# A change to a kernel

A Trainium2 kernel in raw Bass. Each change is traced through the code before it is run; then its result is given, and at the end why.

## The inputs

From the reference program:

~~~python
D_MODEL = 1024
BATCH = 1
SEQ = 256
DEPTH = 2
DEC_BATCH = 8
DEC_SEQ = 1
PAST_LEN = 2048
PAGE_SIZE = 128
N_AB_LAYERS = (DEPTH + 1) // 2
N_C_LAYERS = DEPTH // 2
CHUNK = 64
GLA_HEADS = 4
GLA_DK = D_MODEL // 2 // GLA_HEADS
GLA_DV = D_MODEL // GLA_HEADS
GLA_KEY = GLA_HEADS * GLA_DK
GLA_VAL = GLA_HEADS * GLA_DV
GLA_RANK = 16
GLA_NORMALIZER = 16.0
SSD_INNER = D_MODEL
SSD_HEADDIM = 64
SSD_HEADS = SSD_INNER // SSD_HEADDIM
SSD_STATE = 128
SSD_GROUPS = 2
SSD_CONV = 4
SSD_CONV_DIM = SSD_INNER + 2 * SSD_GROUPS * SSD_STATE
HG_EXPAND = 128
HG_HEADS = D_MODEL // HG_EXPAND
HG_F = HG_HEADS * HG_EXPAND
HG_I = D_MODEL
HG_DI = HG_I // HG_HEADS
N_EXPERTS = 16
N_GROUPS = 4
EXPERTS_PER_GROUP = N_EXPERTS // N_GROUPS
TOP_K = 2
D_FF_EXPERT = 512
ALPHA = (2 * DEPTH) ** 0.25
BETA = (8 * DEPTH) ** -0.25
EPS = 1e-5
AB_SPLITS = (GLA_KEY, GLA_KEY, GLA_VAL, GLA_VAL, GLA_RANK, SSD_INNER, SSD_CONV_DIM, SSD_HEADS)
AB_IN = sum(AB_SPLITS)
C_IN = sum(C_SPLITS)
~~~

The reference program's inputs, by name, type and shape:

~~~text
x_prompt: float32 [1, 256, 1024]
x_sample: float32 [8, 1, 1024]
state_gla: float32 [1, 8, 4, 128, 256]
state_ssd: float32 [1, 8, 16, 128, 64]
state_conv: float32 [1, 8, 3, 1536]
state_hgrn: float32 [1, 8, 8, 128, 128]
w_in_ab: float32 [1, 1024, 5664]
w_gk2: float32 [1, 16, 512]
b_gk2: float32 [1, 512]
gla_norm_w: float32 [1, 256]
conv_w: float32 [1, 4, 1536]
conv_b: float32 [1, 1536]
dt_bias: float32 [1, 16]
a_log: float32 [1, 16]
d_skip: float32 [1, 16]
ssd_norm_w: float32 [1, 1024]
w_out_ab: float32 [1, 2048, 1024]
w_in_c: float32 [1, 1024, 4096]
lower_bounds: float32 [2, 1024]
hg_norm_w: float32 [1, 128]
w_out_c: float32 [1, 1024, 1024]
router_w: float32 [1024, 16]
router_bias: float32 [16]
w_gate: float32 [2, 16, 1024, 512]
w_up: float32 [2, 16, 1024, 512]
w_down: float32 [2, 16, 512, 1024]
ln1_w: float32 [2, 1024]
ln1_b: float32 [2, 1024]
ln2_w: float32 [2, 1024]
ln2_b: float32 [2, 1024]
~~~

## The kernel

This version passes the check below. Parts that the changes do not touch are left out, as marked.

~~~python
import itertools
from contextlib import ExitStack
import concourse.bass as bass
from concourse import mybir
F32 = mybir.dt.float32
ALU = mybir.AluOpType
ACT = mybir.ActivationFunctionType
AX = mybir.AxisListType.X
P = 128
D = 1024
DC = D // P
NP = 256
# ... lines 13 to 21 left out
E_N, E_G, E_K, FF = 16, 4, 2, 512
# ... lines 23 to 26 left out
QUADS = E_N // E_G
ROWS = P // E_G
DCAP = NB // 2
PCAP = ROWS - DCAP
# ... lines 31 to 33 left out
BIG = 1.0e30
# ... lines 35 to 41 left out
C_POINTS = [12] + [(DC * 12 + sum(C_FEED) * h + at) // DC
                   for h in range(8) for at in (sum(C_FEED[:4]), sum(C_FEED[:7]), sum(C_FEED))]
ROUTER_W = 32
VEC_N = V_N + DC * ROUTER_W + E_N + 8
# ... lines 46 to 57 left out
AB_POINTS = [AB_GLA] + [(DC * AB_GLA + HEAD_POINTS[2] * h + at) // DC for h in range(4) for at in HEAD_POINTS]
# ... lines 59 to 69 left out
def trunk_program(nc, ins, outs):
# ... lines 71 to 78 left out
    with ExitStack() as ctx:
        def sb(name, shape, dt=F32):
            return ctx.enter_context(nc.sbuf_tensor(name, shape, dt))
        sems = {}
        def sem(name):
            if name not in sems:
                sems[name] = ctx.enter_context(nc.semaphore(name))
            return sems[name]
        bank = [ctx.enter_context(nc.psum_tensor(f"bank{i}", [P, 512], F32)) for i in range(8)]
        ring = sb("ring", [P, SLOTS, SLOT_W])
        xT = sb("xT", [P, DC, T])
        A = sb("A", [P, AB_CHUNKS, T])
        W = sb("W", [P, 10880])
        ident = sb("ident", [P, P])
        ones = sb("ones", [P, P])
        mean_ones = sb("mean_ones", [P, P])
        causal = sb("causal", [P, P])
        restart = sb("restart", [P, NP])
        vecs = sb("vecs", [P, VEC_N])
        cols = vecs[:, 0:V_N]
        router = vecs[:, V_N:V_N + DC * ROUTER_W].rearrange("p (c e) -> p c e", e=ROUTER_W)
        rbias = vecs[:, V_N + DC * ROUTER_W:V_N + DC * ROUTER_W + E_N]
        dskip = vecs[:, V_N + DC * ROUTER_W + E_N:VEC_N]
        small = sb("small", [16, 4])
        lbc = sb("lbc", [P, 3, 8])
        score = sb("score", [P, 3, E_N])
# ... lines 105 to 111 stand in the diff
        iota = sb("iota", [P, ROWS])
        over = sb("over", [P, 1], mybir.dt.int32)
        eps_col = sb("eps_col", [P, 1])
        spread = sb("spread", [P, 3072])
        XB = spread[:, :].rearrange("p (b n) -> p b n", n=512)
        def area(base, *shape):
            n = 1
            for s in shape:
                n *= s
            assert base + n <= W.shape[1]
            v = W[:, base:base + n]
            if len(shape) == 2:
                v = v.rearrange("p (a b) -> p a b", a=shape[0])
            if len(shape) == 3:
# ... lines 126 to 160 left out
        MOE_HALVES = 6 * E_N
# ... lines 162 to 176 left out
        def half_index(q, i, half, g):
            return QUAD_HALVES * q + 8 * i + 4 * half + g
        def expert_half(layer, q, i, half, g):
            return home_of(HOMES[layer][half_index(q, i, half, g)]).rearrange("p (c n) -> p c n", c=4)
        def expert_ready(eng, layer, q, i, half):
            n = halves_read(layer, q, i, half) - 1
            eng.wait_ge(sem(f"moe_filled{n % FILLS}"), 64 * (n // FILLS + 1))
        def halves_read(layer, q, i, half):
            return 6 * (QUADS * layer + q) + 2 * i + half + 1
# ... lines 186 to 195 left out
        class Steps:
            def __init__(self, eng, name):
                self.eng, self.sem, self.n = eng, sem(name), 0
            def add(self, ins):
                ins.then_inc(self.sem, 1)
                self.n += 1
            def settle(self):
                self.eng.wait_ge(self.sem, self.n)
            def run(self, ins):
                self.add(ins)
                self.settle()
# ... lines 207 to 217 left out
        BLOCK_PARTS = (slice(0, P), slice(P, T))
# ... lines 219 to 234 left out
        def gathered(eng, affine, i, n):
            eng.wait_ge(sem("gather_ready"), 4 * n + (i + 1))
            for c in (2 * i, 2 * i + 1):
                at = 8 * (n // QUADS) + c
                done = affine(xg[:, c, :, 0:PCAP],
                              gather_bank(i)[:, c % 2 * 8 * PCAP:(c % 2 + 1) * 8 * PCAP].rearrange("p (r s) -> p r s", r=8),
                              cols[:, V_LN1W + at:V_LN1W + at + 1], cols[:, V_LN1B + at:V_LN1B + at + 1])
# ... lines 242 to 247 left out
        def _(sp):
# ... lines 249 to 264 left out
            def fill(n, src):
# ... lines 266 to 272 left out
            def fill_first(src):
                for half in range(2):
                    part = slice(HALF_W * half, HALF_W * (half + 1))
                    sp.dma_start(place_of(AB_IN0)[:, part], src[:, part]).then_inc(
                        sem("slot_filled0" if half else "first_filled"), 16)
# ... lines 278 to 291 left out
            def fill_expert(layer, k):
                q, r = divmod(k, QUAD_HALVES)
                i, r = divmod(r, 8)
                half, g = divmod(r, 4)
# ... lines 296 to 302 left out
                n = halves_read(layer, q, i, half) - 1
                sp.dma_start(home_of(home), src[:, HALF_W * half:HALF_W * (half + 1)]).then_inc(
# ... lines 305 to 310 left out
            def fill_over(layer):
                sp.wait_ge(sem("over_known"), layer + 1)
                flag = sp.value_load(over[0:1, 0:1], min_val=0, max_val=1)
                with sp.If(flag > 0):
                    sp.wait_ge(sem("moe_read"), MOE_HALVES // 4 * (layer + 1))
                    with sp.Fori(0, E_N) as e:
                        sp.wait_ge(sem("over_read"), E_N * layer + e + 1)
                        for i, src in enumerate(expert_views(layer, bass.ds(e, 1))):
                            sp.dma_start(ring[:, i, :], src).then_inc(sem(f"over_filled{i}"), 16)
                    sp.wait_ge(sem("over_read"), E_N * (layer + 1) + 1)
                if layer == 0:
                    with sp.If(flag < 1):
                        for i in range(3):
                            sp.sem_inc(sem(f"over_filled{i}"), 16 * E_N)
# ... lines 325 to 327 left out
            for g in range(11):
                if g:
                    fill(AB_IN0 + g, w_ab[g])
                if g == 1:
                    for i in range(2):
                        fill(GLA_ST0 + i, st_gla[i])
                if g == 2:
                    for i in range(2):
                        fill(SSD_ST0 + i, st_ssd[i])
            for g in range(4):
                fill(AB_OUT0 + g, w_oab[g])
            fill_experts(0)
            fill_over(0)
            for g in range(4):
                if g == 1:
                    sp.wait_ge(sem("norm_roots"), 2)
                fill(c_in(g), w_c[g])
            for i in range(2):
                fill(HG_ST0 + i, st_hgrn[i])
            for g in range(4, 8):
                fill(c_in(g), w_c[g])
            for g in range(2):
                fill(C_OUT0 + g, w_oc[g])
# ... lines 351 to 361 left out
        gkg = sb("gkg", [P, 4, T])
        decx = sb("decx", [P, 8, NB])
        glan_half = sb("glan_half", [P, 2])
# ... lines 365 to 374 left out
        pairs = area(9408, 2, 192)
# ... lines 376 to 404 left out
        hms = sb("hms", [P, 2, 4])
        READ = area(9248, 256)
        def query_columns(h):
            at = 5632 + 256 * (h % 2)
            return W[:, at:at + 258].rearrange("p (i x) -> p i x", x=129)[:, :, 0:P:32]
        def padded_query(h, b):
            at = 5632 + 256 * (h % 2) + 32 * b
            return W[:, at:at + 32]
# ... lines 413 to 426 left out
        def v_spread(layer, h, b):
            if layer == 0:
                return spread[:, 256 * b:256 * (b + 1)]
            at = 1024 * (h % 2) + 128 * b
            return spread[:, at:at + 128]
# ... lines 432 to 463 left out
        s_steps = W[:, 10544:10672]
        s_egd = s_steps.rearrange("p (h b) -> p b h", h=SSD_HEADS)
        dtT_rows = sb("dtT", [P, 3, T])
        dtT = dtT_rows[0:16]
        @block.gpsimd
        def _(pool):
            st = Steps(pool, "pool_steps")
            st.add(pool.memset(ident[:, :], 0.0))
            st.add(pool.memset(ones[:, :], 1.0))
            st.add(pool.memset(mean_ones[:, :], 1.0 / D))
            st.add(pool.memset(causal[:, :], 1.0))
            st.add(pool.memset(strict[:, :], 1.0))
            st.add(pool.memset(eps_col[:, :], EPS))
# ... lines 477 to 483 stand in the diff
            st.settle()
            st.add(pool.tensor_copy(iota[:, 0:PCAP], over_iota[:, 0:PCAP].bitcast(mybir.dt.int32)))
            st.add(pool.memset(iota[:, PCAP:ROWS], -1.0))
            st.add(pool.affine_select(out=ident[:, :], in_=ident[:, :], compare_op=ALU.not_equal, fill=1.0, base=0,
                                      pattern=[[-1, P]], channel_multiplier=1))
            st.add(pool.affine_select(out=causal[:, :], in_=causal[:, :], compare_op=ALU.is_ge, fill=0.0, base=0,
                                      pattern=[[1, P]], channel_multiplier=-1))
            st.add(pool.affine_select(out=strict[:, :], in_=strict[:, :], compare_op=ALU.is_ge, fill=0.0, base=-1,
                                      pattern=[[1, P]], channel_multiplier=-1))
            st.add(pool.memset(restart[:, :].rearrange("p (c t) -> p c t", t=C)[:, :, 0:1], 0.0))
            for i in range(2):
# ... lines 495 to 502 stand in the diff
            st.add(pool.memset(W[:, 5632:6144], 0.0))
            st.add(pool.memset(dtT_rows[:, :, :], 0.0))
            st.settle()
            pool.sem_inc(sem("consts_made"), 1)
            def store_prompt_state(layer, h, dv, dst_p):
                pool.wait_ge(sem("heads_states_ready"), 4 * layer + h + 1)
                pool.dma_start(dst_p[0, 0, h], ST[:, h % 2, NC - 1, 0:dv]).then_inc(
                    sem(f"heads_prompt_state_stored{h % 2}"), 16)
            def prompt_states_stored(heads):
                for i in range(2):
                    pool.wait_ge(sem(f"heads_prompt_state_stored{i}"), 16 * heads // 2)
            def spread_v(layer, h, dv):
                n = 4 * layer + h
# ... lines 516 to 520 left out
                at = 1024 * v_home(layer, h)
                pool.dma_start(spread[:, at:at + NB * dv],
                               v_rows[layer][h:h + 1].rearrange("o b v -> o (b v)").to_broadcast([P, NB * dv])).then_inc(
                    sem(f"heads_dec_spread{v_home(layer, h)}"), 16)
            def gate_head_gla(h):
# ... lines 526 to 530 left out
                st.settle()
# ... lines 532 to 534 left out
                st.settle()
# ... lines 536 to 540 left out
                st.settle()
# ... lines 542 to 559 left out
            def decay_ssd(h):
                g, half = h // 2, h % 2
                if h == 0:
                    pool.wait_ge(sem("steps_spread"), 16)
                slot_ready(pool, SSD_ST0 + half)
                for b in range(HALF * half, HALF * (half + 1)):
                    s = ssd_state(g, b)
                    st.add(pool.tensor_tensor(s, s, s_egd[:, b, 8 * g:8 * g + 8].rearrange("p (h o) -> p h o", o=1)
                                              .to_broadcast([P, 8, 64]), ALU.mult))
                st.settle()
# ... lines 570 to 587 left out
            pool.dma_start(s_steps, step_rows.rearrange("o h a -> o (h a)").to_broadcast([P, NB * SSD_HEADS])
                           ).then_inc(sem("steps_spread"), 16)
            def spread_eg(g):
                for i in range(2):
                    pool.dma_start(s_eg[64 * i:64 * i + 64, :].rearrange("p (j t) -> p j t", t=CS),
                                   eg_rows.rearrange("(g j i) t -> g i j t", g=2, i=2)[g:g + 1, i].to_broadcast([64, 4, CS])
                                   ).then_inc(sem("eg_spread"), 16)
            def spread_g(g):
                pool.dma_start(W[:, 0:2048], g_rows[g:g + 1].rearrange("g c h t -> g (c h t)").to_broadcast([P, 2048])
                               ).then_inc(sem("g_spread"), 16)
            def spread_x(g):
# ... lines 599 to 603 left out
                for i, (dst, b0, b1) in enumerate(((XB, 0, 6), (XB_LATE, 6, NB))):
                    pool.dma_start(dst.rearrange("p b n -> p (b n)"),
                                   xd_rows[g:g + 1, b0:b1].rearrange("g b n -> g (b n)").to_broadcast([P, 512 * (b1 - b0)])
# ... lines 607 to 642 left out
            def expert_start(layer):
                pool.wait_ge(sem("decode_inputs"), 2 * layer + 1)
                for g in range(E_G):
                    st.add(pool.tensor_copy(xg[:, :, g:2 * E_G:E_G, PCAP:ROWS],
                                            normed_decode.rearrange("p c (b i) -> p c b i", b=2)))
                st.settle()
# ... lines 649 to 663 left out
            st.settle()
# ... lines 665 to 685 left out
        def _(pe):
            pe.sem_inc(sem("over_read"), 1)
            def wake_clock(count):
                pe.wait_ge(sem("pool_steps"), 2)
                for i in range(count):
                    pe.matmul(bank[0][:, 0:P], ones[:, :], ones[:, :], start=True, stop=True)
            def project_small():
                pe.wait_ge(sem("w_small_loaded"), 16)
                for half in range(2):
                    pe.wait_ge(sem(f"x_loaded{half}"), 16)
                    for c in range(4 * half, 4 * half + 4):
# ... lines 697 to 730 left out
            def gated_heads(layer, nh, dv, qa, ka, va, v_ready, between, fill, tail=lambda: None):
# ... lines 732 to 746 left out
                def scores(h):
# ... lines 748 to 751 left out
                    for c in range(NC):
                        s = slice(c * C, (c + 1) * C)
# ... lines 754 to 756 left out
                    for i in range(NC // 2):
                        s = slice(i * P, (i + 1) * P)
                        tr = pe.transpose(bank[3][:, s], hb["EL"][:, s], ident[:, :])
                    tr.then_inc(sem("heads_k_turned"), 1)
                def update(h):
                    hb = head_area(h)
                    pe.wait_ge(sem("heads_kv_copied"), 3 * (H0 + h) + 3)
                    for c in range(NC):
                        rows = slice(C * (c % 2), C * (c % 2) + C)
# ... lines 766 to 768 left out
                def outputs(h):
# ... lines 770 to 774 left out
                    for i in range(2):
# ... lines 776 to 787 left out
                        else:
                            fill(h, 8)
# ... lines 790 to 818 left out
                for h in range(nh):
                    fill(h, 0)
                    if h + 1 < nh:
                        turn_v(h + 1)
                    fill(h, 1)
                    fill(h, 2)
                    if h >= 1:
                        turn_out(h - 1)
                    fill(h, 3)
                    if h + 1 < nh:
                        scores(h + 1)
                    fill(h, 4)
                    fill(h, 5)
                    fill(h, 6)
                    fill(h, 7)
                    outputs(h)
                    fill(h, 9)
                    if h + 1 < nh:
                        update(h + 1)
                    fill(h, 10)
                    fill(h, 11)
                tail()
                turn_out(nh - 1)
            def decays_token_major():
                pe.wait_ge(sem("dt_steps"), 2)
                t = bank[6]
                for c in range(NCS):
                    s = slice(c * CS, (c + 1) * CS)
# ... lines 847 to 849 left out
                for c in range(NCS):
                    mm = pe.matmul(t[:, 80 + 16 * c:96 + 16 * c],
                                   dtT[:, 1, (c + 1) * CS - 1:(c + 1) * CS].to_broadcast([16, P]), ident[0:16, 0:16],
# ... lines 853 to 861 left out
            for g in range(2):
# ... lines 863 to 866 left out
                for c in range(NCS):
                    s = slice(c * CS, (c + 1) * CS)
# ... lines 869 to 872 left out
                for c in range(NCS):
                    s = slice(c * CS, (c + 1) * CS)
                    for j in range(4):
                        pe.transpose(bank[1 + c][:, j * P:(j + 1) * P], A[:, XS0 + 4 * g + j, s], ident[:, :])
                for c in range(NCS):
                    s = slice(c * CS, (c + 1) * CS)
                    mm = pe.matmul(bank[4][:, c * P:(c + 1) * P], BT[:, s], CT[:, s], start=True, stop=True)
                mm.then_inc(sem("ssd_turned"), 1)
                def square_sums(of):
                    pe.wait_ge(sem("ssd_squared"), of + 1)
                    for j in range(4):
                        mm = pe.matmul(bank[3][:, 0:T], ones[:, :], s_sq[:, j, :], start=(j == 0), stop=(j == 3))
# ... lines 885 to 964 left out
            def norm_squares(k):
                if k % 2 == 0:
                    for c in range(DC):
                        pe.wait_ge(sem("norm_squares"), SQUARES * (k // 2) + c + 1)
                        mm = pe.matmul(square_bank(k)[:, 0:T], ones[:, :], lnsq[:, c, :], start=(c == 0), stop=(c == DC - 1))
                else:
                    for b, part in enumerate(BLOCK_PARTS):
                        for j, (c0, c1) in enumerate(SCATTER):
                            pe.wait_ge(sem("norm_squares"), SQUARES * (k // 2) + DC + 3 * b + j + 1)
                            for c in range(c0, c1):
                                mm = pe.matmul(square_bank(k)[:, part], ones[:, :], lnsq[:, c, part],
                                               start=(c == 0), stop=(c == DC - 1))
                mm.then_inc(sem("norm_sum"), 1)
            def experts(layer):
# ... lines 979 to 994 left out
                pe.wait_ge(sem("moe_logits"), 3 * layer + 2)
                for b, n in enumerate((P, P, NB)):
                    pe.matmul(bank[2][0:n, 288 + 16 * b:304 + 16 * b], logits4[:, b * P:b * P + n], quarter[:, :],
                              start=True, stop=False)
                    mm = pe.matmul(bank[2][0:n, 288 + 16 * b:304 + 16 * b], ones[:, 0:n], folded_bias[:, 0:E_N],
                                   start=False, stop=True)
                mm.then_inc(sem("moe_logits"), 1)
                for i in range(1, 4):
                    turn_tokens(i)
                def keep_clock(count):
                    for i in range(count):
                        pe.matmul(bank[0][:, 0:P], ident[:, :], causal[:, :], start=True, stop=True)
                stage_wait(pe, 3 * layer + 3)
# ... lines 1008 to 1014 stand in the diff
                L0 = QUADS * layer
                def gather(q):
                    for i in range(4):
                        if q == 1 and i == 0:
                            pe.wait_ge(sem("moe_slots"), 2 * layer + 2)
                            pe.wait_ge(sem("pt_copied"), 3 * (layer + 1))
                        if q >= 2 and i == 2:
                            pe.wait_ge(sem("moe_added"), 12 * (L0 + q - 1))
                        for c in range(2):
                            for b in range(2):
                                at = (2 * c + b) * E_G * PCAP
                                mm = pe.matmul(gather_bank(i)[:, at:at + E_G * PCAP],
                                               xtm[:, b, (2 * i + c) * P:(2 * i + c + 1) * P],
                                               SEL[:, q, b, :, 0:PCAP], start=True, stop=True)
                        mm.then_inc(sem("gather_ready"), 1)
                def gate_up(q, i):
                    for half in range(2):
                        expert_ready(pe, layer, q, i, half)
                        w = [expert_half(layer, q, i, half, g) for g in range(E_G)]
                        for b in range(2):
                            out = up_bank(b) if i else gate_bank(b)
                            for c in range(4 * half, 4 * half + 4):
                                if i == 0 and b == 0 and c % 2 == 0:
                                    pe.wait_ge(sem(f"xg_copied{c // 2 % 2}"), 2 * (L0 + q) + c // 4 + 1)
                                for g in range(E_G):
                                    mm = pe.matmul(out[ROWS * g:ROWS * (g + 1), :], xg[:, c, E_G * b + g, :], w[g][:, c % 4, :],
                                                   start=(c == 0), stop=(c == DC - 1))
                            if b == 0 and half == 1:
                                mm.then_inc(sem("block_done"), 1)
                        mm.then_inc(sem("moe_read"), 1)
                def turn_hidden(q, b):
                    pe.wait_ge(sem("moe_hidden"), 2 * (L0 + q) + b + 1)
                    for f in range(4):
                        tr = pe.transpose(gate_bank(b)[:, f * P:(f + 1) * P], hid[:, b, f * P:(f + 1) * P], ident[:, :])
                    tr.then_inc(sem("moe_turned"), 1)
                def down(q, i):
                    expert_ready(pe, layer, q, 2, i)
                    w = [expert_half(layer, q, 2, i, g) for g in range(E_G)]
# ... lines 1053 to 1063 left out
                def y_ready(q, b, half):
                    if b == 0:
                        pe.wait_ge(sem("y_copied0"), 2 * (L0 + q) + half + 1)
                    elif q + 1 == QUADS and half == 1:
                        pe.wait_ge(sem("y_copied_late"), layer + 1)
                    else:
                        pe.wait_ge(sem("y_copied1"), (2 * QUADS - 1) * layer + 2 * q + half + 1)
# ... lines 1071 to 1091 left out
                pe.wait_ge(sem("moe_slots"), 2 * layer + 1)
# ... lines 1093 to 1095 left out
                for q in range(QUADS):
                    gate_up(q, 0)
                    if q == 0:
                        turn_weights()
                        flag = pe.value_load(over[0:1, 0:1], min_val=0, max_val=1)
# ... lines 1101 to 1112 left out
                return flag
            def over_experts(layer, flag):
                E0 = E_N * layer
                with pe.If(flag > 0):
# ... lines 1117 to 1119 left out
                    for b in range(2):
                        tr = pe.transpose(bank[7][0:16, b * P:(b + 1) * P], rt[:, 6, b, :], ident[:, :])
                    tr.then_inc(sem("over_gates"), 1)
                    with pe.Fori(0, E_N) as e:
# ... lines 1124 to 1133 left out
                                    mm = pe.matmul(bank[2 * i + f % 2][:, 0:NP], over_slot(i, 8)[:, c, f * P:(f + 1) * P],
                                                   xT[:, c, 0:NP], start=(c == 0), stop=(c == DC - 1))
                            mm.then_inc(sem("over_gu"), 1)
                        pe.wait_ge(sem("over_filled2"), 16 * x + 16)
                        pe.wait_ge(sem("over_hidden"), 4 * x + 6)
                        for d in range(DC):
                            pe.wait_ge(sem("over_added"), DC * x + d + 1)
                            for f in range(4):
                                mm = pe.matmul(bank[4 + d % 2][:, 0:NP], over_slot(2, 8)[:, 4 * (d // 4) + f, (d % 4) * P:(d % 4 + 1) * P],
                                               oh_[:, f, :], start=(f == 0), stop=(f == 3))
                            mm.then_inc(sem("over_down"), 1)
                        pe.wait_ge(sem("over_down"), DC * x + DC)
                        pe.sem_inc(sem("over_read"), 1)
                    pe.wait_ge(sem("over_added"), DC * E_N * (layer + 1) + 2)
# ... lines 1148 to 1167 stand in the diff
                out_part(m, gla_half + ssd_half)
            residual_sum(0)
            norm_squares(0)
            pe.sem_inc(sem("stage_ended"), 1)
            over_flag = experts(0)
            finish_experts(0, over_flag)
            pe.sem_inc(sem("stage_ended"), 1)
            def project_c(m):
                n, i = c_in(m // 4), m % 4
                slot_ready(pe, n)
                if m >= 2:
                    pe.wait_ge(sem("in1_copied"), m - 1)
                for c in range(DC):
# ... lines 1181 to 1212 left out
            norm_squares(2)
# ... lines 1214 to 1218 left out
        def _(act):
# ... lines 1220 to 1227 left out
            def exps(layer, h):
# ... lines 1229 to 1233 left out
                st.settle()
# ... lines 1235 to 1289 left out
            def gated_heads(layer, nh, dv, between, fill, late_fill):
# ... lines 1291 to 1346 left out
                for h in range(nh):
                    if h + 1 < nh:
                        copy_v(h + 1)
                    fill(h, 0)
# ... lines 1351 to 1354 left out
                    fill(h, 1)
# ... lines 1356 to 1372 left out
            def copy_decays():
# ... lines 1374 to 1378 left out
                st.settle()
# ... lines 1380 to 1387 left out
            st.settle()
            act.sem_inc(sem("w_steps"), 1)
            for g in range(2):
                act.wait_ge(sem("ssd_turned"), 2 * g + 2)
                st.add(act.copy(s_btm[:, :, :], bank[4][:, 256:512].rearrange("p (c k) -> p c k", k=P)))
                st.settle()
# ... lines 1394 to 1403 left out
                st.settle()
# ... lines 1405 to 1428 left out
            def norm_part(k, bcol, after):
                act.preload_act_table_set("natural_log_exp_and_others")
                if k % 2 == 0:
                    for c in range(DC):
                        act.wait_ge(sem("norm_centered"), DC * (k // 2) + c + 1)
                        act.activation(lnsq[:, c, :], xT[:, c, :], ACT.Square, scale=D ** -0.5).then_inc(sem("norm_squares"), 1)
                else:
                    for b, part in enumerate(BLOCK_PARTS):
                        for j, (c0, c1) in enumerate(SCATTER):
                            act.wait_ge(sem("moe_added"), 48 * (k // 2) + 36 + 2 * (3 * b + j + 1))
                            act.activation(lnsq[:, c0:c1, part], xacc[:, c0:c1, part], ACT.Square, scale=D ** -0.5).then_inc(
                                sem("norm_squares"), 1)
# ... lines 1441 to 1451 left out
            def experts(layer):
                E0 = E_N * layer
# ... lines 1454 to 1456 left out
                st.settle()
# ... lines 1458 to 1482 left out
                def turned(q, b):
                    act.wait_ge(sem("moe_turned"), 2 * (L0 + q) + b + 1)
                    act.copy(hT[:, b, :], gate_bank(b)[:, :]).then_inc(sem("hT_copied"), 1)
# ... lines 1486 to 1505 left out
                flag = act.value_load(over[0:1, 0:1], min_val=0, max_val=1)
                for q in range(QUADS):
                    silu(q, 0)
                    silu(q, 1)
                    turned(q, 0)
# ... lines 1511 to 1513 left out
                    turned(q, 1)
# ... lines 1515 to 1518 left out
                with act.If(flag > 0):
                    with act.Fori(0, E_N) as e:
# ... lines 1521 to 1529 left out
                if layer == 0:
                    with act.If(flag < 1):
                        act.sem_inc(sem("over_sel"), E_N)
                        act.sem_inc(sem("over_silu"), 4 * E_N)
# ... lines 1534 to 1568 left out
        def _(dve):
            st = Steps(dve, "dve_steps")
            def tt(out, a, b, op):
                st.run(dve.tensor_tensor(out, a, b, op))
            dve.wait_ge(sem("consts_made"), 1)
            dve.tensor_reduce(quarter[:, :], ident[:, :].rearrange("p (q e) -> p e q", q=4)[:, 0:E_N, :], AX, ALU.add
# ... lines 1575 to 1580 left out
            dve.tensor_tensor(lbc[:, 2, :], cols[:, V_LB + 8:V_LB + 16], cols[:, V_LB:V_LB + 8], ALU.subtract
# ... lines 1582 to 1586 left out
            st.settle()
# ... lines 1588 to 1597 left out
            for c in range(NCS):
                s = slice(c * CS, (c + 1) * CS)
                st.add(dve.tensor_tensor_scan(dtT[:, 1, s], ones[0:16, 0:CS], dtT[:, 2, s], 0.0, ALU.mult, ALU.add))
            st.add(dve.tensor_copy(dtT[:, 1, NP:T], dtT[:, 2, NP:T]))
            st.settle()
            dve.sem_inc(sem("dt_steps"), 1)
            def conv_steps(i):
# ... lines 1605 to 1610 left out
                for k in range(3):
# ... lines 1612 to 1619 left out
                    st.settle()
# ... lines 1621 to 1636 left out
            def gated_heads(layer, nh, dv, qa, ka, ga, oa, scale, q_ready, fill):
                H0, J = 4 * layer, dv // P
                v4 = lambda t: t.rearrange("p (c t) -> p c t", t=C)
                def prep(h):
# ... lines 1641 to 1643 left out
                    st.add(dve.tensor_tensor(v4(hb["E1"]), G4, G4[:, :, C // 2 - 1:C // 2].to_broadcast([P, NC, C]),
                                             ALU.subtract))
                    st.add(dve.tensor_tensor(v4(hb["EL"]), G4[:, :, C - 1:C].to_broadcast([P, NC, C]), G4, ALU.subtract))
                    st.settle()
                    dve.sem_inc(sem("heads_g_scanned"), 1)
                def prods(h):
# ... lines 1650 to 1657 left out
                    st.settle()
# ... lines 1659 to 1662 left out
                def mask(h):
# ... lines 1664 to 1666 left out
                    for k in range(2):
                        rows = slice(C * k, C * k + C)
                        st.add(dve.tensor_tensor(SC_BLOCKS[rows, NC // 2 * (h % 2):NC // 2 * (h % 2 + 1), rows],
                                                 score_bank(layer)[rows, 0:P].rearrange("p (i t) -> p i t", t=C),
                                                 causal[rows, rows].rearrange("p (o t) -> p o t", o=1)
                                                 .to_broadcast([C, NC // 2, C]), ALU.mult))
                    st.settle()
# ... lines 1674 to 1687 left out
                def decode(h, half):
                    if half == 0:
                        dve.wait_ge(sem("heads_decayed"), H0 + h + 1)
                        dve.wait_ge(sem(f"heads_dec_spread{v_home(layer, h)}"), 16 * v_loads(layer, h))
                    for b in range(4 * half, 4 * half + 4):
# ... lines 1693 to 1696 left out
                def sums(h):
                    n = H0 + h
                    for i, squares in enumerate((HSQ, READ)):
                        dve.wait_ge(sem("heads_squared"), 2 * n + i + 1)
                        red = dve.tensor_reduce(hms[:, h % 2, 2 * i:2 * i + 2 - i],
                                                squares[:, 0:(2 - i) * dv].rearrange("p (i v) -> p i v", v=dv), AX, ALU.add)
                        st.add(red)
                    st.settle()
                    dve.sem_inc(sem("heads_sums"), 1)
                def scaled(h):
# ... lines 1707 to 1711 left out
                    st.settle()
# ... lines 1713 to 1725 left out
                for h in range(nh):
# ... lines 1727 to 1731 left out
                    fill(h, "first")
                    if h >= 1:
                        place_reads(h - 1)
                    fill(h, "scores")
# ... lines 1736 to 1742 left out
                    fill(h, "late")
# ... lines 1744 to 1748 left out
                    sums(h)
# ... lines 1750 to 1752 left out
                    fill(h, "end")
# ... lines 1754 to 1759 left out
            st.run(dve.tensor_tensor(s_w[:, :, :], s_el[:, :, :], s_tm[:, 0:2, :], ALU.subtract))
# ... lines 1761 to 1763 left out
            for g in range(2):
                hs = slice(8 * g, 8 * g + 8)
                def per_head(a, n, w=64):
                    return a.rearrange("p (h o) -> p h o", o=1).to_broadcast([n, 8, w])
# ... lines 1768 to 1783 left out
                st.add(dve.tensor_tensor(s_g0[:, :, :], bank[4][:, 0:256].rearrange("p (c t) -> p c t", t=P),
                                         causal[:, :].rearrange("p (o t) -> p o t", o=1).to_broadcast([P, NCS, P]), ALU.mult))
                st.settle()
# ... lines 1787 to 1791 left out
                def distances(pr):
                    dve.wait_ge(sem("g_spread"), 16 * (g + 1))
                    for i in range(2):
                        for c in range(NCS):
                            hh = 2 * pr + i
                            st.add(dve.tensor_scalar(s_E[:, c, hh, :], s_E[:, c, hh, :],
                                                     s_tm[:, c, 8 * g + hh:8 * g + hh + 1], 0.0, ALU.subtract, ALU.min))
                    st.settle()
# ... lines 1800 to 1819 left out
                for c in range(NCS):
                    st.run(dve.tensor_tensor(s_E[:, c, :, :], s_E[:, c, :, :],
                                             s_g0[:, c, :].rearrange("p (o t) -> p o t", o=1).to_broadcast([P, 8, P]), ALU.mult))
# ... lines 1823 to 1848 left out
                st.settle()
# ... lines 1850 to 1876 left out
            def layer_norm(k, src):
                if k % 2 == 0:
                    dve.wait_ge(sem("norm_sum"), 2 * k + 1)
                    for c in range(DC):
                        dve.tensor_tensor(xT[:, c, :], src[:, c, :], mean_bank(k)[:, 0:T], ALU.subtract).then_inc(
                            sem("norm_centered"), 1)
                dve.wait_ge(sem("norm_roots"), k + 1)
            def fold_router(layer):
                at = 8 * layer
                st.run(dve.tensor_tensor(folded, router, cols[:, V_LN1B + at:V_LN1B + at + DC].rearrange(
                    "p (c o) -> p c o", o=1).to_broadcast([P, DC, ROUTER_W]), ALU.mult))
                st.run(dve.tensor_reduce(folded_bias, folded.rearrange("p c e -> p e c"), AX, ALU.add))
                st.run(dve.tensor_tensor(folded, router, cols[:, V_LN1W + at:V_LN1W + at + DC].rearrange(
                    "p (c o) -> p c o", o=1).to_broadcast([P, DC, ROUTER_W]), ALU.mult))
            def rooted_logits(layer):
# ... lines 1892 to 1896 left out
                at = 8 * layer
                def over_chunks(a):
                    return a.rearrange("p (o t) -> p o t", o=1).to_broadcast([P, DC, NB])
                def over_tokens(a):
                    return a.rearrange("p (c o) -> p c o", o=1).to_broadcast([P, DC, NB])
                st.run(dve.tensor_tensor(normed_decode, xT[:, :, NP:T], over_chunks(lnr[:, NP:T]), ALU.mult))
                st.run(dve.tensor_tensor(normed_decode, normed_decode, over_tokens(cols[:, V_LN1W + at:V_LN1W + at + DC]),
                                         ALU.mult))
                st.run(dve.tensor_tensor(normed_decode, normed_decode, over_tokens(cols[:, V_LN1B + at:V_LN1B + at + DC]),
# ... lines 1906 to 1916 left out
                                      ).then_inc(sem("norm_done_dve"), 1)
                scale(0)
                scale(1)
                scale(2)
                scale(3)
                scale(4)
                shift(3)
                scale(5)
                scale(6)
                shift(5)
                scale(7)
                shift(7)
                dve.wait_ge(sem("norm_done_dve"), 3 * (k + 1))
# ... lines 1930 to 1937 stand in the diff
                def each(t, n):
                    return t.rearrange("p n (e o) -> p n e o", o=1).to_broadcast([P, n, 4, 4])
                def other(t, n):
                    return t.rearrange("p n (o j) -> p n o j", o=1).to_broadcast([P, n, 4, 4])
                def turned(t):
                    return t.rearrange("p n e j -> p n j e")
                def table(t, n):
                    return t[:, :].rearrange("p (n e j) -> p n e j", n=1, e=4).to_broadcast([P, n, 4, 4])
                def wins_of(k, n):
# ... lines 1947 to 1999 stand in the diff
                    gathered(dve, affine, i, QUADS * layer)
                norm_scale(2 * layer, V_LN1W + 8 * layer, V_LN1B + 8 * layer)
                def over_gates():
                    st.run(dve.tensor_scalar(t1[:, 0:2, :], place, PCAP + 0.5, None, ALU.is_gt))
                    tt(rt[:, 6, 0:2, :], t1[:, 0:2, :], gate[:, 0:2, :], ALU.mult)
                def weigh_decode(b):
                    st.add(dve.tensor_tensor(
                        WS2_SLOTS[:, :, b, :, PCAP:ROWS],
                        ident[0:NB, DCAP * b:DCAP * (b + 1)].rearrange("p (q g i) -> p q g i", q=1, g=1).to_broadcast(
                            [NB, QUADS, E_G, DCAP]),
                        gate[0:NB, 2, :].rearrange("p (g q o) -> p q g o", q=QUADS, o=1).to_broadcast([NB, QUADS, E_G, DCAP]),
                        ALU.mult))
                st.add(dve.memset(WS2, 0.0))
                for q in range(QUADS):
                    st.add(dve.tensor_tensor(WS_SLOTS[:, q], SEL[:, q], over_rows(gate[:, :, :], q), ALU.mult))
                st.settle()
                for b in range(2):
                    weigh_decode(b)
                st.settle()
                dve.sem_inc(sem("moe_weighted"), 1)
                over_gates()
                st.settle()
            def experts(layer):
                E0 = E_N * layer
# ... lines 2024 to 2048 left out
                def minus_mean():
                    mean = mean_bank(2 * layer + 1)[:, 0:T]
                    return dve.tensor_tensor(xacc[:, :, :], xacc[:, :, :], mean.rearrange(
                        "p (o t) -> p o t", o=1).to_broadcast([P, DC, T]), ALU.subtract)
                def centred_copies():
                    q = QUADS - 1
                    for i in range(2):
                        dve.wait_ge(sem("block_done"), 4 * (L0 + q) + i + 3)
                        st.add(dve.tensor_reduce(row_means[:, 0, i:i + 1], down_bank(i, 0)[:, :], AX, ALU.add))
# ... lines 2058 to 2060 left out
                        st.add(dve.tensor_reduce(row_means[:, 1, i:i + 1], down_bank(i, 1)[:, :], AX, ALU.add))
# ... lines 2062 to 2064 left out
                def block_mean(b):
                    st.settle()
# ... lines 2067 to 2069 left out
                def add_back(q):
                    for b in range(2):
                        for j, (c0, c1) in enumerate(SCATTER):
# ... lines 2073 to 2077 left out
                            for part, of in ((slice(P * b, P * (b + 1)), slice(0, P)), (slice(NP, T), slice(P, SPREAD_N))):
                                dve.tensor_tensor(xacc[:, c0:c1, part], xacc[:, c0:c1, part], back[:, :, of], ALU.add).then_inc(
                                    sem("moe_added"), 1)
                flag = dve.value_load(over[0:1, 0:1], min_val=0, max_val=1)
# ... lines 2082 to 2093 left out
                with dve.If(flag > 0):
# ... lines 2095 to 2097 left out
                    with dve.Fori(0, E_N) as e:
                        x = E0 + e
                        dve.tensor_copy(osel, ident[0:16, bass.ds(e, 1)].to_broadcast([16, P])).then_inc(sem("over_sel"), 1)
# ... lines 2101 to 2113 left out
                    dve.wait_ge(sem("over_added"), DC * E_N * (layer + 1) + 2)
                    dve.wait_ge(sem("over_resummed"), 2 * layer + 1)
                    minus_mean().then_inc(sem("over_resummed"), 1)
                if layer == 0:
                    with dve.If(flag < 1):
                        for name, k in (("gates", 2), ("sel", E_N), ("weighted", 4 * E_N),
                                        ("hidden", 4 * E_N), ("added", DC * E_N)):
# ... lines 2121 to 2157 left out
def kernel(**inputs):
# ... lines 2159 to 2178 left out
    laid = {
# ... lines 2180 to 2185 left out
        "vectors": np.concatenate(
            [columns(v[n]) for n in ("b_gk2", "gla_norm_w", "ssd_norm_w", "ln1_w", "ln1_b", "ln2_w", "ln2_b", "hg_norm_w",
                                     "lower_bounds")]
            + [np.pad(v["router_w"].reshape(DC, P, E_N), ((0, 0), (0, 0), (0, ROUTER_W - E_N))).transpose(1, 0, 2).reshape(P, -1),
               np.broadcast_to(v["router_bias"], (P, E_N)),
# ... lines 2191 to 2216 left out
~~~

## The check

Each version is built for the chip and then run in the instruction-level simulator with its race detector on. The run must end, and the outputs must be finite and agree with the reference within bounds. A version can fail by a data race, a semaphore race, a deadlock, NaN or inf, wrong values, a read of memory that it has not written, or a refusal by the build. The simulator fills memory that was never written with NaN and refuses most reads of bytes that still belong to an earlier tile.

## Change 1, to the kernel above

~~~diff
--- before.py
+++ after.py
@@ -105,7 +105,6 @@
         gate = sb("gate", [P, 3, E_N])
         rt = sb("rt", [P, 8, 3, E_N])
         later = sb("later", [P, 16])
-        itself = sb("itself", [P, 16])
         wins = sb("wins", [P, 8])
         quarter = sb("quarter", [P, E_N])
         strict = sb("strict", [P, P])
@@ -477,7 +476,6 @@
             st.add(pool.memset(score[:, :, :], 0.5))
             st.add(pool.memset(restart[:, :], 1.0))
             st.add(pool.memset(later[:, :], 1.0))
-            st.add(pool.memset(itself[:, :], 0.0))
             for i in range(2):
                 st.add(pool.iota(rt[:, 0, i, 0:4].bitcast(mybir.dt.int32), pattern=[[-1, 4]], base=2 + i, channel_multiplier=0))
             st.add(pool.iota(over_iota.bitcast(mybir.dt.int32), pattern=[[1, 64]], base=1, channel_multiplier=0))
@@ -495,8 +493,6 @@
                 st.add(pool.tensor_copy(wins[:, 4 * i:4 * i + 4], rt[:, 0, i, 0:4].bitcast(mybir.dt.int32)))
             four = lambda t: t[:, :].rearrange("p (a b) -> p a b", a=4)
             st.add(pool.affine_select(out=four(later), in_=four(later), compare_op=ALU.is_ge, fill=0.0, base=-1,
-                                      pattern=[[-1, 4], [1, 4]], channel_multiplier=0))
-            st.add(pool.affine_select(out=four(itself), in_=four(itself), compare_op=ALU.not_equal, fill=-BIG, base=0,
                                       pattern=[[-1, 4], [1, 4]], channel_multiplier=0))
             st.settle()
             st.add(pool.memset(SC_BLOCKS, 0.0))
@@ -1008,7 +1004,8 @@
                 keep_clock(10)
                 pe.wait_ge(sem("moe_chosen"), layer + 1)
                 chosen = rt[:, 3, :, :]
-                pe.matmul(bank[3][:, 0:2 * E_N], strict[:, :], chosen[:, 0:2, :], start=True, stop=True)
+                pe.matmul(bank[3][:, 0:2 * E_N], strict[:, :], chosen[:, 0:2, :], start=True, stop=True).then_inc(
+                    sem("moe_places"), 1)
                 pe.matmul(bank[3][:, 2 * E_N:4 * E_N], ones[:, :], chosen[:, 0:2, :], start=True, stop=True).then_inc(
                     sem("moe_places"), 1)
                 keep_clock(4)
@@ -1148,20 +1145,17 @@
                     for c in range(DC):
                         mm = norm_sum(2 * layer + 1, xacc, c)
                     mm.then_inc(sem("over_resummed"), 1)
-                    if layer == 0:
-                        norm_squares(1)
+                    norm_squares(2 * layer + 1)
             def settle_over():
                 for name, k in (("gates", 1), ("sel", E_N), ("gu", 4 * E_N), ("down", DC * E_N), ("read", E_N),
                                 ("resummed", 2)):
                     pe.sem_inc(sem("over_" + name), k)
             def finish_experts(layer, flag):
-                if layer == 0:
-                    with pe.If(flag < 1):
-                        norm_squares(1)
+                with pe.If(flag < 1):
+                    norm_squares(2 * layer + 1)
+                    if layer == 0:
                         settle_over()
                 over_experts(layer, flag)
-                if layer == 1:
-                    norm_squares(3)
             for m in range(4):
                 out_part(m, ssd_half)
             for m in range(4, DC):
@@ -1930,8 +1924,9 @@
             def affine(out, x, w, b):
                 return dve.tensor_scalar(out, x, w, b, ALU.mult, ALU.add)
             def route(layer):
+                st.add(dve.memset(pairs[:, 1, :].rearrange("p (n x) -> p n x", x=16)[:, :, 0:16:5], 0.0))
                 dve.wait_ge(sem("moe_scores"), layer + 1)
-                sel, t1, top, oh = (rt[:, i, :, :] for i in range(4))
+                sel, t1, oh = rt[:, 0, :, :], rt[:, 2, :, :], rt[:, 3, :, :]
                 mx = rt[:, 4, :, 0:1]
                 grp = rt[:, 5, :, 0:4]
                 tt(sel, score[:, :, :], rbias[:, :].rearrange("p (o e) -> p o e", o=1).to_broadcast([P, 3, E_N]), ALU.add)
@@ -1947,53 +1942,56 @@
                     return wins[:, 4 * k:4 * k + 4].rearrange("p (n e) -> p n e", n=1).to_broadcast([P, n, 4])
                 v = rt[:, 0, :, :].rearrange("p b (g i) -> p (b g) i", i=4)
                 w = rt[:, 1, :, :].rearrange("p b (g i) -> p (b g) i", i=4)
-                top2 = rt[:, 2, :, :].rearrange("p b (g i) -> p (b g) i", i=4)
-                both, beats = (pairs[:, i, :].rearrange("p (n e j) -> p n e j", e=4, j=4) for i in range(2))
+                sums = pairs[:, 0, 0:72].rearrange("p (n x) -> p n x", x=6)
+                beats = pairs[:, 1, :].rearrange("p (n e j) -> p n e j", e=4, j=4)
+                beats_at = pairs[:, 1, :].rearrange("p (n x) -> p n x", x=16)
                 gbeats, gdiff = (rt[:, i, :, :].rearrange("p b (e j) -> p b e j", j=4) for i in (7, 3))
                 gw, gsel = rt[:, 5, :, 4:8], rt[:, 6, :, 0:4]
-                st.add(dve.tensor_tensor(both, each(v, 12), other(v, 12), ALU.add))
-                st.add(dve.tensor_tensor(beats, each(v, 12), other(v, 12), ALU.is_ge))
-                st.settle()
-                st.add(dve.tensor_tensor(both, both, table(itself, 12), ALU.add))
-                st.add(dve.tensor_tensor(beats, beats, table(later, 12), ALU.mult))
-                st.settle()
-                st.run(dve.tensor_reduce(grp, pairs[:, 0, :].rearrange("p (b g x) -> p b g x", b=3, g=4), AX, ALU.max))
-                st.add(dve.tensor_tensor(both, beats, turned(beats), ALU.subtract))
+                at = 0
+                for gap in (1, 2, 3):
+                    n = 4 - gap
+                    st.add(dve.tensor_tensor(sums[:, :, at:at + n], v[:, :, 0:n], v[:, :, gap:4], ALU.add))
+                    at += n
+                for gap in (1, 2, 3):
+                    n = 4 - gap
+                    above, below = slice(gap, gap + 5 * (n - 1) + 1, 5), slice(4 * gap, 16, 5)
+                    st.add(dve.tensor_tensor(beats_at[:, :, above], v[:, :, 0:n], v[:, :, gap:4], ALU.is_ge))
+                    st.add(dve.tensor_tensor(beats_at[:, :, below], v[:, :, gap:4], v[:, :, 0:n], ALU.is_gt))
+                dve.wait_ge(st.sem, st.n - 6)
+                st.run(dve.tensor_reduce(grp, pairs[:, 0, 0:72].rearrange(
+                    "p (b g x) -> p b g x", b=3, g=4), AX, ALU.max))
                 st.add(dve.tensor_tensor(gbeats, each(grp, 3), other(grp, 3), ALU.is_ge))
-                st.settle()
-                st.add(dve.tensor_reduce(w, both, AX, ALU.add))
-                st.add(dve.tensor_tensor(gbeats, gbeats, table(later, 3), ALU.mult))
-                st.settle()
-                st.add(dve.tensor_tensor(top2, w, wins_of(0, 12), ALU.is_ge))
-                st.add(dve.tensor_tensor(gdiff, gbeats, turned(gbeats), ALU.subtract))
-                st.settle()
+                st.add(dve.tensor_reduce(w, beats, AX, ALU.add))
+                dve.wait_ge(st.sem, st.n - 1)
+                st.run(dve.tensor_tensor(gbeats, gbeats, table(later, 3), ALU.mult))
+                st.run(dve.tensor_tensor(gdiff, gbeats, turned(gbeats), ALU.subtract))
                 st.run(dve.tensor_reduce(gw, gdiff, AX, ALU.add))
                 st.run(dve.tensor_tensor(gsel, gw, wins_of(1, 3), ALU.is_ge))
-                st.run(dve.tensor_tensor(oh.rearrange("p b (g i) -> p b g i", i=4), top.rearrange("p b (g i) -> p b g i", i=4),
-                                         gsel.rearrange("p b (g o) -> p b g o", o=1).to_broadcast([P, 3, 4, 4]), ALU.mult))
-                dve.sem_inc(sem("moe_chosen"), 1)
+                dve.scalar_tensor_tensor(oh.rearrange("p b (g i) -> p b g i", i=4), rt[:, 1, :, :].rearrange(
+                    "p b (g i) -> p b g i", i=4), 1.5, gsel.rearrange("p b (g o) -> p b g o", o=1).to_broadcast([P, 3, 4, 4]),
+                    ALU.is_ge, ALU.mult).then_inc(sem("moe_chosen"), 1)
+                dve.wait_ge(sem("moe_chosen"), layer + 1)
                 tt(gate[:, :, :], score[:, :, :], oh, ALU.mult)
-                st.run(dve.tensor_reduce(mx, gate[:, :, :], AX, ALU.add))
-                st.run(dve.reciprocal(mx, mx))
-                tt(gate[:, :, :], gate[:, :, :], mx.to_broadcast([P, 3, E_N]), ALU.mult)
-                dve.wait_ge(sem("moe_places"), layer + 1)
                 place = rt[:, 7, 0:2, :]
                 psum = bank[3][:, 0:2 * E_N].rearrange("p (b e) -> p b e", e=E_N)
+                dve.wait_ge(sem("moe_places"), 2 * layer + 1)
                 st.run(dve.scalar_tensor_tensor(place, psum, 1.0, oh[:, 0:2, :], ALU.add, ALU.mult))
                 def over_rows(a, q):
                     return a[:, 0:2, q:E_N:E_G].rearrange("p b (g o) -> p b g o", o=1).to_broadcast([P, 2, E_G, ROWS])
                 def one_hot(q):
-                    st.add(dve.tensor_tensor(
+                    return dve.tensor_tensor(
                         SEL[:, q], iota[:, :].rearrange("p (b g s) -> p b g s", b=1, g=1).to_broadcast([P, 2, E_G, ROWS]),
-                        over_rows(rt[:, 7, :, :], q), ALU.is_equal))
-                one_hot(0)
-                st.add(dve.tensor_reduce(mx[:, 0, :], bank[3][:, 2 * E_N:4 * E_N], AX, ALU.max))
-                st.settle()
-                dve.sem_inc(sem("moe_slots"), 1)
+                        over_rows(rt[:, 7, :, :], q), ALU.is_equal)
+                one_hot(0).then_inc(sem("moe_slots"), 1)
+                st.run(dve.tensor_reduce(mx, gate[:, :, :], AX, ALU.add))
+                st.run(dve.reciprocal(mx, mx))
+                tt(gate[:, :, :], gate[:, :, :], mx.to_broadcast([P, 3, E_N]), ALU.mult)
                 for q in range(1, QUADS):
-                    one_hot(q)
-                st.add(dve.tensor_scalar(over[:, :], mx[:, 0, :], PCAP + 0.5, None, ALU.is_gt))
-                st.settle()
+                    st.add(one_hot(q))
+                dve.wait_ge(sem("moe_places"), 2 * layer + 2)
+                st.run(dve.tensor_reduce(mx[:, 0, :], bank[3][:, 2 * E_N:4 * E_N], AX, ALU.max))
+                st.run(dve.tensor_scalar(over[:, :], mx[:, 0, :], PCAP + 0.5, None, ALU.is_gt))
+                dve.wait_ge(sem("moe_slots"), 2 * layer + 1)
                 dve.sem_inc(sem("moe_slots"), 1)
                 dve.sem_inc(sem("over_known"), 1)
                 for i in (1, 3):
~~~

### Trace

1. Hunks in order.
   - `itself` loses its buffer, its memset and its affine_select.
   - The first matmul into `bank[3]` gains an increment of `moe_places`, making two per layer.
   - `norm_squares(2 * layer + 1)` now stands in both branches of `flag` for both layers.
   - `route` memsets the diagonal of `pairs[:, 1]` before the `moe_scores` wait.
   - Pair sums and comparisons become sliced operations. `top` goes, and `oh` comes from one scalar_tensor_tensor that increments `moe_chosen`.
   - `place` is computed after `moe_places` reaches `2 * layer + 1`. `one_hot(0)` carries the first `moe_slots` increment. The totals reduce moves behind `2 * layer + 2`.

2. Removal of `itself`. Besides its own affine_select, its only printed reader was `table(itself, 12)`, removed here. Pool step counts drop by two. The printed waits use `st.n`, or `pe.wait_ge(sem("pool_steps"), 2)`, which covers the first two memsets (`ident`, `ones`), still first. No trouble.

3. Do the pair sums keep their meaning? `sums` is `pairs[:, 0, 0:72]`, or 12 groups of 6.
   - Gap 1 fills 0:3, gap 2 fills 3:5, gap 3 fills 5:6. All six are written.
   - Their maximum is the sum of the two largest values, as before with the diagonal masked by -BIG.
   - The reduce views 72 as 3 x 4 x 6 and writes `grp` [P, 3, 4]. Shapes agree.

4. Do the comparisons fill all 16 cells?
   - Above, gap 1: slice(1, 12, 5) gives 1, 6, 11. Gap 2: 2, 7. Gap 3: 3. These are cells (e, e+gap).
   - Below, gap 1: slice(4, 16, 5) gives 4, 9, 14. Gap 2: 8, 13. Gap 3: 12.
   - The memset covers 0, 5, 10, 15. Sixteen cells, each once.
   - Old: `later` kept j > e, and `w` was later-wins minus earlier-losses, tested against `wins` = 2, 1, 0, -1. That equals "total wins at least 2", a tie going to the lower index.
   - New: >= above, > below, `w` counts wins and is tested against 1.5. The two agree, ties included.

5. Is the early memset safe? `pairs = area(9408, 2, 192)`, so `pairs[:, 1]` spans W columns 9600 to 9792. `READ = area(9248, 256)` ends at 9504 and misses it. Other W areas are in lines left out, as are the waits DVE made just before `route`. Nothing printed shows a clash. The memset is counted in `st`, and the first `tt` settles it.

6. Partial waits on `st.sem`.
   - After nine adds (three sums, six comparisons), `st.n - 6` covers the sums. The Trainium skill's PSUM page calls VectorE's queue strict FIFO, and all increments come from that one queue.
   - `st.run` of `grp` then waits for the full count, comparisons included, so `w` may read `beats`.
   - `st.n - 1` after `gbeats` and `w` covers `gbeats`. The next `st.run` covers `w`. Every same-engine read has its wait.

7. `oh` lies in rt plane 3, which `gdiff` also used. `gdiff` was last read by the `gw` reduce, settled. `gsel` is settled. The instruction increments `moe_chosen`, and DVE waits for `layer + 1` before `gate` reads `oh`. `place` overwrites plane 7, whose `gbeats` reader is settled. Operands are in SBUF from partition 0, so they are legal. Closed by `dve.wait_ge(sem("moe_chosen"), layer + 1)`.

8. `norm_squares` in the branches. With flag 0 the first `pe.If` runs it. With flag 1 `over_experts` runs it after `over_resummed`. Exactly one runs per layer, so `norm_sum` advances by the same amount. For layer 1 the DVE side performs `minus_mean().then_inc(sem("over_resummed"), 1)` with no layer test. Balanced in the printed lines.

9. `moe_places` in layer 0. PE issues matmul M1 into `bank[3][:, 0:32]`, increment to 1, then M2 into `bank[3][:, 32:64]`, increment to 2. Both come from PE, and the skill says matmuls complete in program order, so value 1 means M1. Layer 1 gives 3 and 4, against waits of 3 and 4. Counts fit.

10. What does DVE do at value 1? It executes `dve.scalar_tensor_tensor(place, psum, 1.0, ...)` with `psum = bank[3][:, 0:2 * E_N]`.
    - Is M2 ordered with that read? PE has no wait between M1 and M2, and DVE's wait for `2 * layer + 2` comes only after `place`, `one_hot(0)`, the `gate` work and the other one-hots.
    - M2 writes all 128 partitions of bank 3, and the read covers all 128 partitions of the same 2 KiB bank.
    - Columns 0:32 and 32:64 are disjoint, so the bytes do not overlap.
    - The skill's PSUM page states that a TensorE write and a VectorE read on one bank and quadrant collide even at disjoint columns, with wrong data read, and that guarding must be by bank and quadrant, not address. M2's `start=True` clears only bits, so that alone harms nothing.
    - The old code waited for the increment on M2, which ordered both matmuls before the read. That order is gone. An unordered PE write and DVE read on bank 3 remain.

11. Could DVE's own delay order them? If DVE is late, M2 has finished, but no wait expresses this. DVE needs only the `gate` multiply after `moe_chosen`, while PE needs `moe_chosen` for both matmuls. M2 follows M1 directly, so M2 is streaming when M1's increment arrives. In layer 1 the pattern is the same.

12. Totals read against later PE writes. DVE formerly read `bank[3][:, 32:64]` before the first `moe_slots` increment. Now `one_hot(0)` releases PE at `pe.wait_ge(sem("moe_slots"), 2 * layer + 1)` while the totals reduce is still to come. If a gather or gate bank is bank 3, PE could overwrite the totals. `gather_bank` and `gate_bank` are in lines left out, so this stays open and is not counted.

13. `moe_slots`. `one_hot(0)` gives 2·layer+1. DVE waits for that value, then `sem_inc` gives 2·layer+2. The other one-hots are settled by the later `st.run`. Second `over_known` likewise. `WS_SLOTS` reads SEL after these waits. Closed.

14. Weighing. The arithmetic, the partial waits and the branch counts hold. What remains is step 10: the `place` read of bank 3 is unordered with M2's write into the same bank and quadrants, on both layers. Step 12 may add an overwrite. The doubt is whether the detector judges bank conflicts at disjoint columns by ordering or only by actual overlap. The forecast is a PSUM bank conflict reported as a data race.

Verdict before the run: it fails with a data race (chance of passing: 27 in 100).

### Result

The version was refused by the build.

~~~text
AssertionError: scalar_tensor_tensor: in1 lowers to [[384, 128], [16, 3], [1, 4], [0, 4]], which has 3 free dimensions of more than one element; the compiler back end takes at most two besides the partition dimension (contiguous dimensions merge: slice or rearrange the operand so that they do, or issue one scalar_tensor_tensor per outer index) (the compiler back end: "ScalarTensorTensor instruction requires 2D or 3D inputs")
  line 2205, in kernel: trunk_program(nc, ins, outs)
  line 1562, in trunk_program: @block.vector
  line 2125, in _: route(0)
  line 1970, in route: dve.scalar_tensor_tensor(oh.rearrange("p b (g i) -> p b g i", i=4), rt[:, 1, :, :].rearrange(
~~~

## Trying a fix

The message refuses the `scalar_tensor_tensor` that writes `oh`. Its second tensor is `gsel`, `rt[:, 6, :, 0:4]` broadcast over four experts: step 16 with count 3, step 1 with count 4, step 0 with count 4. Only four of each 16 columns are taken, so the first two do not merge, and a step of 0 cannot merge with the step of 1. That makes three free dimensions where this instruction takes two. The change set it off by fusing the test against 1.5 with the multiply, which the old kernel did as a `tensor_tensor`. This repair keeps the 1.5 test and the increment of `moe_chosen` on the final writer. One contiguous test into `t1`, then the old form of multiply, does so. The other fused call, for `place`, has contiguous operands.

~~~diff
--- before.py
+++ after.py
@@ -1968,7 +1968,8 @@
                 st.run(dve.tensor_reduce(gw, gdiff, AX, ALU.add))
                 st.run(dve.tensor_tensor(gsel, gw, wins_of(1, 3), ALU.is_ge))
-                dve.scalar_tensor_tensor(oh.rearrange("p b (g i) -> p b g i", i=4), rt[:, 1, :, :].rearrange(
-                    "p b (g i) -> p b g i", i=4), 1.5, gsel.rearrange("p b (g o) -> p b g o", o=1).to_broadcast([P, 3, 4, 4]),
-                    ALU.is_ge, ALU.mult).then_inc(sem("moe_chosen"), 1)
+                st.run(dve.tensor_scalar(t1, rt[:, 1, :, :], 1.5, None, ALU.is_ge))
+                dve.tensor_tensor(oh.rearrange("p b (g i) -> p b g i", i=4), t1.rearrange("p b (g i) -> p b g i", i=4),
+                                  gsel.rearrange("p b (g o) -> p b g o", o=1).to_broadcast([P, 3, 4, 4]),
+                                  ALU.mult).then_inc(sem("moe_chosen"), 1)
                 dve.wait_ge(sem("moe_chosen"), layer + 1)
                 tt(gate[:, :, :], score[:, :, :], oh, ALU.mult)
~~~

The `tensor_tensor` has the operand shapes that passed before the change, and the test reads one contiguous run. Plane 2 is idle here, `w` and `gsel` are settled, and `st.run` orders the test before the multiply. One step is added to `st.n`, on which the printed waits adapt, and no buffer grows. The refusal hid the questions about bank 3 in steps 10 and 12 and the early memset of step 5; these keep the forecast moderate. Chance of passing: 66 in 100.

The patched version failed with a data race.

~~~text
PsumBankConflict: PSUM bank conflict (core 0): DVE READ(bank3) and the earlier PE WRITE(bank3) both use PSUM bank 3, partitions 0-31, and nothing orders them: the earlier instruction is PE instruction #826 and engine DVE is only synchronized with PE instructions through #825. Two engines may not access one 2048-byte PSUM bank within the same 32-partition quadrant at the same time, reads included and whether or not their bytes overlap (here partitions 0-127 on PE and 0-127 on DVE): the bank is one single-ported RAM per partition and the hardware does not arbitrate. On trn2 the NEFF runs to completion and NRT reports TRAINIUM_NC_ERROR_TYPE_PSUM_COLLISION (NRT_EXEC_COMPLETED_WITH_ERR, code 1004), a colliding read can return corrupted data and a colliding Activation or DVE write is mostly dropped; measured for every pairing of a PE write, an Activation read or write and a DVE read or write in one block, clean across quadrants and across banks. Order the two with a semaphore wait, or put them on different banks. (neuron-cc's scheduler fences such pairs, in a pass concourse does not run; T
~~~

### A second try, on top of the first

The build accepts the first patch, so that fault is gone and one it hid now shows, the one step 10 found. The message's DVE read is the `place` operation on `bank[3][:, 0:2 * E_N]`. PE #826 is the second matmul, into columns 32 to 64, and #825 the first, whose increment satisfies the wait for `2 * layer + 1`. The message is cut after its remark on the scheduler. The repair here orders both matmuls before the read, so DVE waits for `2 * layer + 2` there. The totals reduce reads the same bank after `one_hot(0)` lets PE on to its gathers, which likely reach bank 3, the risk of step 12. It therefore moves before that release, into `t1`, since `mx` is wanted by the normalisation and `t1` is idle until `over_gates`. Another bank would rest on left-out lines.

~~~diff
--- before.py
+++ after.py
@@ -1976,5 +1976,5 @@
                 place = rt[:, 7, 0:2, :]
                 psum = bank[3][:, 0:2 * E_N].rearrange("p (b e) -> p b e", e=E_N)
-                dve.wait_ge(sem("moe_places"), 2 * layer + 1)
+                dve.wait_ge(sem("moe_places"), 2 * layer + 2)
                 st.run(dve.scalar_tensor_tensor(place, psum, 1.0, oh[:, 0:2, :], ALU.add, ALU.mult))
                 def over_rows(a, q):
@@ -1984,4 +1984,5 @@
                         SEL[:, q], iota[:, :].rearrange("p (b g s) -> p b g s", b=1, g=1).to_broadcast([P, 2, E_G, ROWS]),
                         over_rows(rt[:, 7, :, :], q), ALU.is_equal)
+                st.run(dve.tensor_reduce(t1[:, 0, 0:1], bank[3][:, 2 * E_N:4 * E_N], AX, ALU.max))
                 one_hot(0).then_inc(sem("moe_slots"), 1)
                 st.run(dve.tensor_reduce(mx, gate[:, :, :], AX, ALU.add))
@@ -1990,7 +1991,5 @@
                 for q in range(1, QUADS):
                     st.add(one_hot(q))
-                dve.wait_ge(sem("moe_places"), 2 * layer + 2)
-                st.run(dve.tensor_reduce(mx[:, 0, :], bank[3][:, 2 * E_N:4 * E_N], AX, ALU.max))
-                st.run(dve.tensor_scalar(over[:, :], mx[:, 0, :], PCAP + 0.5, None, ALU.is_gt))
+                st.run(dve.tensor_scalar(over[:, :], t1[:, 0, 0:1], PCAP + 0.5, None, ALU.is_gt))
                 dve.wait_ge(sem("moe_slots"), 2 * layer + 1)
                 dve.sem_inc(sem("moe_slots"), 1)
~~~

The wait now counts both increments of the layer, so no PE write to bank 3 is open when DVE reads it. The totals are settled before `moe_slots` first rises, as in the old order. `t1` was last read by the product into `oh`, which DVE has awaited, and nothing printed writes it before `over` is made. Counts stay two per layer. Left are the early memset in `pairs` and the moved `norm_squares`, whose neighbours are partly left out. Chance of passing: 77 in 100.

The patched version passed the check.

The runs confirm both cures for the check: `oh` passes the build, and `place` no longer races on bank 3; the patched version was not run on a chip. It gives up the early start of `place` and the late totals reduce, and no wait is now met by the first matmul's increment alone. That PE's gathers reach bank 3 was a guess at left-out lines, and no run tested moving the totals alone.

## Why change 1 failed

The limit that decides comes from the build message: `scalar_tensor_tensor` takes at most two free dimensions besides the partition, counted after merging. Before the change the same broadcast of `gsel` stood in a `tensor_tensor`, which the build accepted. The second fault falls under the PSUM page's rule, to guard by bank and quadrant; the old single increment, on the second matmul, met it.

On a chip. The build refuses this version, so no program exists and nothing reaches a chip.

The trace in hindsight. Step 7 went wrong: "Operands are in SBUF from partition 0, so they are legal." It assumed that memory and start partition settle legality, and never wrote out the steps and counts, although the shape of `rt`, the slice `0:4` and the broadcast were printed. Step 1 had noted that `oh` now comes from a different instruction, yet no step compared the two instructions' operand limits. Step 14 then said that what remained was step 10, and the verdict's data race is not the failure that the build reported.

Step 10's fault is separate and real for the check. The build stopped first, and once the operand was repaired the run reported that very pair. This also settles step 14's doubt: the detector judges by bank, quadrant and ordering, not by overlap of bytes. Step 12 rightly stayed open, and no run settled it, since the patched version reads the totals before `moe_slots` first rises.

To carry over. For each `scalar_tensor_tensor`, above all one made by fusing a `tensor_tensor`, write out each operand's [step, count] list, merge what is contiguous, and check that at most two free dimensions of more than one element remain; a broadcast over a partial slice of padded rows does not merge.
